# A change to a kernel

A Trainium2 kernel in Tile. Each change is traced through the code before it is run; then its result is given, and at the end why.

## The inputs

From the reference program:

~~~python
D_MODEL = 1024
BATCH = 1
SEQ = 512
DEPTH = 1
PLE_DIM = 256
SSM_WIDTH = D_MODEL // 2
SSM_GROUP = 16
SSM_GROUPS = SSM_WIDTH // SSM_GROUP
SSM_STATE = 64
POOL_WIDTH = D_MODEL // 2
POOL_WINDOWS = (2, 4, 8, 16)
POOL_GROUPS = len(POOL_WINDOWS)
POOL_GROUP_DIM = POOL_WIDTH // POOL_GROUPS
N_BRANCHES = 2
IN_PROJ_WIDTH = SSM_WIDTH + POOL_WIDTH + N_BRANCHES * D_MODEL
N_EXPERTS = 32
TOP_K = 4
D_EXPERT = D_MODEL
SWIGLU_LIMIT = 7.0
SWIGLU_ALPHA = 1.702
EXPERT_BLOCK = 128
LN_EPS = 1e-5
DEEPNORM_ALPHA = (2.0 * DEPTH) ** 0.25
DEEPNORM_BETA = (8.0 * DEPTH) ** -0.25
kernel_name = "hybrid_s5_pool_moe_deepnorm"
~~~

The reference program's inputs, by name, type and shape:

~~~text
x: float32 [1, 512, 1024]
p: float32 [1, 1, 512, 256]
w_in: float32 [1, 1024, 3072]
ssm_lambda_re: float32 [1, 32, 64]
ssm_lambda_im: float32 [1, 32, 64]
ssm_log_step: float32 [1, 32]
ssm_b_re: float32 [1, 32, 64, 16]
ssm_b_im: float32 [1, 32, 64, 16]
ssm_c_re: float32 [1, 32, 16, 64]
ssm_c_im: float32 [1, 32, 16, 64]
ssm_d: float32 [1, 32, 16]
w_glu_val: float32 [1, 512, 1024]
w_glu_gate: float32 [1, 512, 1024]
w_pool_group: float32 [1, 4, 128, 128]
pool_scale: float32 [1, 512]
w_pool_proj: float32 [1, 512, 1024]
w_out: float32 [1, 1024, 1024]
ln1_g: float32 [1, 1024]
ln1_b: float32 [1, 1024]
w_router: float32 [1, 1024, 32]
b_router: float32 [1, 32]
w_gate: float32 [1, 32, 1024, 1024]
b_gate: float32 [1, 32, 1024]
w_up: float32 [1, 32, 1024, 1024]
b_up: float32 [1, 32, 1024]
w_down: float32 [1, 32, 1024, 1024]
b_down: float32 [1, 32, 1024]
w_ple_gate: float32 [1, 1024, 1024]
w_ple_proj: float32 [1, 256, 1024]
ln2_g: float32 [1, 1024]
ln2_b: float32 [1, 1024]
~~~

## The kernel

This version passes the check below. Parts that the changes do not touch are left out, as marked.

~~~python
import math
from contextlib import ExitStack
import numpy as np
import concourse.bacc as _bacc
import concourse.bass as bass
import concourse.tile as tile
from concourse import mybir
from concourse.bass_utils import run_bass_kernel_spmd
from concourse.masks import make_identity
F32 = mybir.dt.float32
F32R = mybir.dt.float32r
BF16 = mybir.dt.bfloat16
I32 = mybir.dt.int32
U32 = mybir.dt.uint32
AF = mybir.ActivationFunctionType
OP = mybir.AluOpType
AX = mybir.AxisListType
PSUM = bass.MemoryType.PSUM
DRAM = bass.MemoryType.DRAM
T, D, E, K = 512, 1024, 32, 4
G, PS, H = 32, 64, 16
SW = 512
GP = G // 2
L, NCH = 4, 128
WINDOWS = (2, 4, 8, 16)
ALPHA = 2.0 ** 0.25
EPS = 1e-5
LIMIT = 7.0
SW_ALPHA = 1.702
# ... lines 30 to 36 stand in the diff
PMAT = (4, 6, 7, 9)
QVEC = (0, 4, 10, 15)
QTAB = (2, 4, 9, 14)
QMAT = (3, 8, 11, 17)
QOUT = (4, 9, 14, 18)
QST = (5, 10, 15, 18)
QY = (8, 13, 17, 23)
def _fl(v):
    return float(np.float32(v))
def layer(tc, x, xT, pT, ssm, ssm_d, log_step, w_in, w_val, w_glg, w_pg, pscale, w_pp, w_out,
          ln1_g, ln1_b, w_r, b_r, w_gate, b_gate, w_up, b_up, w_down, b_down, w_pleg, w_plep,
# ... lines 48 to 50 left out
    with top:
        _layer(top, tc, nc, x, xT, pT, ssm, ssm_d, log_step, w_in, w_val, w_glg, w_pg, pscale, w_pp,
               w_out, ln1_g, ln1_b, w_r, b_r, w_gate, b_gate, w_up, b_up, w_down, b_down, w_pleg,
               w_plep, ln2_g, ln2_b, out, dbg or {})
def _layer(top, tc, nc, x, xT, pT, ssm, ssm_d, log_step, w_in, w_val, w_glg, w_pg, pscale, w_pp,
           w_out, ln1_g, ln1_b, w_r, b_r, w_gate, b_gate, w_up, b_up, w_down, b_down, w_pleg,
           w_plep, ln2_g, ln2_b, out, dbg):
    V = nc.vector
    S = nc.scalar
    P = nc.gpsimd
    TE = nc.tensor
    keep = top.enter_context(tc.tile_pool(name="keep", bufs=1))
    dram = top.enter_context(tc.tile_pool(name="dram", bufs=1, space=DRAM))
    psum = top.enter_context(tc.tile_pool(name="psum", bufs=1, space=PSUM))
    def acc():
        return psum.tile([128, 512], F32, tag="acc", name="acc", bufs=4)
    def sacc():
        return psum.tile([128, 512], F32, tag="ss", name="ss", bufs=2)
    def tps():
        return psum.tile([128, 512], F32, tag="tp", name="tp", bufs=2)
    def bc(ap, parts):
        return bass.AP(tensor=ap.tensor, offset=ap.offset, ap=[[0, parts]] + [list(q) for q in ap.ap])
    fring = {"pool": None}
# ... lines 74 to 79 left out
    def split(v, h, l, lo_eng=None):
        S.copy(h, v)
        (lo_eng or V).tensor_tensor(l, v, h.bitcast(F32), op=OP.subtract)
    def wtile(src, k0, kb, c0, ncol, lo_eng=None):
        v = load_raw(src, k0, kb, c0, ncol)
        hl = []
        for t_ in ("hi", "lo"):
            hl.append(fring["pool"].tile([128, 1024], F32R, tag=t_, name=t_, bufs=fring[t_]).rearrange("p (k c) -> p k c", k=kb))
# ... lines 88 to 90 left out
        TE.matmul(o, lhsT=lh, rhs=rh, start=start, stop=False)
        TE.matmul(o, lhsT=lh, rhs=rl, start=False, stop=False)
        TE.matmul(o, lhsT=ll, rhs=rh, start=False, stop=stop)
    ident = keep.tile([128, 128], F32, name="ident")
    make_identity(nc, ident)
    hd = dram.tile([T, D], F32, name="hd")
    lst = dram.tile([T * E, 4], I32, name="lst")
    acc_d = dram.tile([T, D], F32, name="acc_d")
    tab = dram.tile([N_CAND, 1], I32, name="tab")
    fpool = tc.alloc_tile_pool(name="front", bufs=1, side="right", reuse_waits="tile")
    fring.update(pool=tc.alloc_tile_pool(name="fring", bufs=1, side="right", reuse_waits="tile"), raw=5, hi=4, lo=4)
    mix = tc.alloc_tile_pool(name="mix", bufs=1, side="right", reuse_waits="tile")
    pbr = tc.alloc_tile_pool(name="pbr", bufs=1, side="right", reuse_waits="tile")
    sp = tc.alloc_tile_pool(name="ssm", bufs=1, reuse_waits="tile")
    xa = [[fpool.tile([128, 4, 512], F32R, tag=t_, name=t_, bufs=2) for t_ in ("ahi", "alo")] for _ in range(2)]
    xh = lambda k: xa[k // 4][0][:, k % 4]
    xl = lambda k: xa[k // 4][1][:, k % 4]
    v_u = sp.tile([128, GP, 2, L, H], F32, tag="vz", name="v_u", bufs=1)
    pj = [acc() for _ in range(L)]
    for kk in range(4):
        c_ = slice(2 * (kk % 2), 2 * (kk % 2) + 2)
        if kk == 0:
            rx, rw = (fring["pool"].tile([128, 2, 512], F32, tag="raw", name="raw", bufs=fring["raw"]) for _ in range(2))
            w_ = [fring["pool"].tile([128, 2, 512], F32R, tag=t_, name=t_, bufs=fring[t_]) for t_ in ("hi", "lo")]
# ... lines 115 to 120 left out
        else:
            split(load_raw(xT, 2 * kk, 2, 0, 512), xa[kk // 2][0][:, c_], xa[kk // 2][1][:, c_])
            w_ = wtile(w_in, 2 * kk, 2, 0, 512)
# ... lines 124 to 145 left out
    def ts(o, i, a, op, b=None, op1=None):
        if b is None:
            V.tensor_scalar(o, i, a, None, op0=op)
        else:
            V.tensor_scalar(o, i, a, b, op0=op, op1=op1)
        return o
    def tt(o, a, b, op):
        V.tensor_tensor(o, a, b, op=op)
        return o
    def stt(o, a, s, b, op0, op1):
        V.scalar_tensor_tensor(o, a, s, b, op0=op0, op1=op1)
        return o
# ... lines 158 to 194 left out
    em, ea = new(), new()
# ... lines 196 to 242 left out
    def cmul(ore, oim, ar, ai, br_, bi_, u1, u2, E_=V):
        E_.tensor_tensor(u1, ar, br_, op=OP.mult)
        E_.tensor_tensor(u2, ai, bi_, op=OP.mult)
        E_.tensor_tensor(ore, u1, u2, op=OP.subtract)
        E_.tensor_tensor(u1, ar, bi_, op=OP.mult)
        E_.tensor_tensor(u2, ai, br_, op=OP.mult)
        E_.tensor_tensor(oim, u1, u2, op=OP.add)
    for a_, b_ in ((1, 1), (2, 1), (2, 2)):
        o_ = a_ + b_
# ... lines 252 to 273 left out
    EB = 16
    eb = sp.tile([128, 2, GP, EB], F32, name="eb")
# ... lines 276 to 294 left out
        pt = tps()
# ... lines 296 to 301 left out
        for n0 in m0:
# ... lines 303 to 318 left out
    P.iota(cnt, pattern=[[1, 16]], base=1, channel_multiplier=0, allow_small_or_imprecise_dtypes=True)
# ... lines 320 to 338 left out
    cpy = lambda e: {"P": P.tensor_copy, "S": S.copy, "V": V.tensor_copy}[e]
# ... lines 340 to 342 left out
    def q_vec(hs):
# ... lines 344 to 349 left out
        for ri in range(2):
            for g2 in range(2):
                q_ = slice(g2 * 64, (g2 + 1) * 64)
# ... lines 353 to 357 left out
        for g2 in range(2):
            q_ = slice(g2 * 64, (g2 + 1) * 64)
# ... lines 360 to 377 left out
    def q_mat(hs):
# ... lines 379 to 381 left out
        for ri in range(2):
            wt = sp.tile([128, HG, 128], F32, tag=f"wt{ri}", name=f"wt{ri}", bufs=1)
            pt = tps()
# ... lines 385 to 388 left out
        kp = tps()
# ... lines 390 to 394 left out
        kk_ = sp.tile([32, HG, L, H], F32, tag="kk", name="kk", bufs=1)
# ... lines 396 to 398 left out
    def q_out(hs):
# ... lines 400 to 404 left out
        for ri in range(2):
            for g2 in range(2):
                q_ = slice(g2 * 64, (g2 + 1) * 64)
                cpy(ENG[2])(qm[ri][q_, :, g2], cp[q_, ri, :, 1:5])
    def q_state(hs):
# ... lines 410 to 416 left out
        v4 = lambda o: o.rearrange("p (g c) -> p g c", g=4)
# ... lines 418 to 434 left out
        tt(hre[:, :, 1:], hre[:, :, 1:], zr[:, :, c1], OP.subtract)
        tt(him[:, :, 1:], him[:, :, 1:], zi[:, :, c1], OP.add)
        Q[hs].update(h=(hre, him))
    def q_y(hs):
        hre, him = Q[hs]["h"]
        y_ = sacc()
        for g in range(HG):
            o = y_[:, g * 128:(g + 1) * 128]
# ... lines 443 to 448 left out
        y_ = y_.rearrange("c (g j h) -> c g j h", g=8, j=L)
        CG = 2.0 * math.sqrt(2.0 / math.pi)
        S.activation(z4, y_, AF.Square)
        ts(z4, z4, _fl(CG * 0.044715), OP.mult, _fl(CG), OP.add)
        tt(z4, y_, z4, OP.mult)
        S.activation(z4, z4, AF.Sigmoid)
        tt(z4, y_, z4, OP.mult)
    bp = mix.tile([128, 8, 512], F32, tag="bp", name="bp", bufs=1)
    def ev_gate_b(m, o):
        S.activation(bp[:, m - 16], o, AF.Sigmoid)
    def ev_gate_a(m, o):
        S.activation(ga[:, m - 8], o, AF.Sigmoid)
    def ev_pp(m, o):
# ... lines 462 to 480 stand in the diff
        pu = pus[g]
        src = pu
        sh = 1
        for lv in range(g + 1):
            dst = wa[:, lv % 2]
            V.tensor_copy(dst[:, :sh], src[:, :sh])
            V.tensor_tensor(dst[:, sh:], src[:, sh:], src[:, :512 - sh], op=OP.add)
            src = dst
            sh *= 2
        w_ = WINDOWS[g]
        oth = wa[:, (g + 1) % 2]
        tt(oth[:, :w_], src[:, :w_], cnt[:, :w_], OP.mult)
        tt(pu[:, :w_], oth[:, :w_], pu[:, :w_], OP.subtract)
        stt(pu[:, w_:], src[:, w_:], 1.0 / w_, pu[:, w_:], OP.mult, OP.subtract)
        S.copy(ph[:, 0], pu)
        tt(ph[:, 1], pu, ph[:, 0].bitcast(F32), OP.subtract)
        return ph
    def pool_mat(g, ph):
        pu = pus[g]
        o = tps()
        mm3(o, wgh[:, g], wgl[:, g], ph[:, 0], ph[:, 1], start=True, stop=True)
        S.activation(pu, o, AF.Copy, scale=psc[:, g:g + 1])
        S.copy(mh[:, g], pu)
        tt(ml[:, g], pu, mh[:, g].bitcast(F32), OP.subtract)
    gb_g = chan_major(w_in, 2, [4, 5], xh, xl, ev_gate_b)
    pp_g = chan_major(w_pp, 1, [0, 1], lambda k: mh[:, k], lambda k: ml[:, k], ev_pp)
    ga_g = chan_major(w_in, 2, [2, 3], xh, xl, ev_gate_a)
    PV = {}
    side = {}
    def at(slot, f, *a):
        side.setdefault(slot, []).append((f, a))
# ... lines 512 to 519 left out
    for slot in range(24):
# ... lines 521 to 524 left out
        g_, n_ = ((up_g, 1) if slot < 4 else (gb_g, 1) if slot < 12 else (pp_g, 2) if slot < 16 else (ga_g, 1))
        for _ in range(n_):
# ... lines 527 to 531 left out
    for kk in range(4):
        pt = tps()
# ... lines 534 to 536 left out
        pv = pt.rearrange("p (i c) -> p i c", i=L)
# ... lines 538 to 541 left out
    late = tc.alloc_tile_pool(name="late", bufs=1, reuse_waits="tile")
# ... lines 543 to 545 left out
    for mp in range(4):
        wv = wtile(w_val, 0, 4, mp * 256, 256)
        wg_ = wtile(w_glg, 0, 4, mp * 256, 256)
        for m in range(2):
            c_ = slice(m * 128, (m + 1) * 128)
            ov_, og = acc(), acc()
            for w_, o in ((wg_, og), (wv, ov_)):
                for k in range(4):
                    mm3(o, w_[0][:, k, c_], w_[1][:, k, c_], zhf(k), zlf(k), start=k == 0, stop=k == 3)
            mm = 2 * mp + m
            mo = [q_[:, mm % 4] for q_ in mg[mm // 4]]
            sg = gap.tile([128, 512], F32, tag="sg", name="sg", bufs=2)
            S.activation(sg, og, AF.Sigmoid)
# ... lines 559 to 561 left out
            split(sg, mo[0], mo[1])
    gap.release()
    mix.release()
    mide = tc.alloc_tile_pool(name="mide", bufs=1, side="right", reuse_waits="tile")
    mid = tc.alloc_tile_pool(name="mid", bufs=1, side="right", reuse_waits="tile")
    late2 = tc.alloc_tile_pool(name="late2", bufs=1, reuse_waits="tile")
    if "merged" in dbg:
        dm = dbg["merged"].rearrange("(k p) t -> p k t", p=128)
        for n0 in range(2):
            for m in range(4):
                sg = mid.tile([128, 512], F32, tag="sg", name="sg", bufs=4)
                tt(sg, mg[n0][0][:, m].bitcast(F32), mg[n0][1][:, m].bitcast(F32), OP.add)
                nc.sync.dma_start(dm[:, n0 * 4 + m], sg)
        mid.release()
        mide.release()
        late2.release()
        late.release()
# ... lines 579 to 585 stand in the diff
    pth = mid.tile([128, 2, 512], F32R, name="pth")
    ptl = mid.tile([128, 2, 512], F32R, name="ptl")
    bdn = mid.tile([3 * E, D], F32R, name="bdn")
    wdt = mid.tile([3 * E, T], F32R, name="wdt")
    hTs = [[fpool.tile([128, 4, 512], F32R, tag=t_, name=t_, bufs=2) for t_ in ("ahi", "alo")] for _ in range(2)]
    def bcast_row(pool, src, n, **kw):
        t_ = pool.tile([128, n], F32, **kw)
        nc.sync.dma_start(t_, bc(src, 128))
        return t_
    g1 = bcast_row(mid, ln1_g, D, tag="lng", name="g1", bufs=1)
    b1 = bcast_row(mid, ln1_b, D, tag="lnb", name="b1", bufs=1)
    brt = bcast_row(mide, b_r, E, name="brt")
    wr = fring["pool"].tile([128, 1024], F32, tag="raw", name="raw", bufs=fring["raw"])[:, :8 * E].rearrange("p (k e) -> p k e", k=8)
    nc.sync.dma_start(wr, w_r.rearrange("(k p) e -> p k e", p=128))
    wr2 = mide.tile([128, 8, 2, E], F32R, name="wr2")
    split(wr, wr2[:, :, 0], wr2[:, :, 1])
    w3 = mide.tile([128, 4, 3, E], F32R, name="w3")
    bdr = fring["pool"].tile([128, 1024], F32, tag="raw", name="raw", bufs=fring["raw"])
    for r_ in range(3):
        nc.sync.dma_start(bdr[r_ * E:(r_ + 1) * E], b_down)
    S.copy(bdn, bdr[:3 * E])
    tt(bdn[2 * E:], bdr[2 * E:3 * E], bdn[2 * E:].bitcast(F32), OP.subtract)
    xgs = [late.tile([128, D], F32, name=f"xg{i}") for i in range(2)]
    for v_ in xgs:
        P.memset(v_, 0.0)
    def ln_stats(rs):
        n_ = len(rs)
        pool, m_, t_, bufs = (late, 2, "ln", 2) if n_ < 3 else (mlow, 4, "l4", 1)
        st, mv, wk, iv_ = (pool.tile([128, *sh], dt_, tag=t_ + x_, name=t_ + x_, bufs=bufs) for sh, dt_, x_ in
                           (((m_, 2, 6), F32, "st"), ((m_, 2), F32, "mv"), ((6, m_), F32, "wk"), ((2, m_), I32, "i")))
# ... lines 616 to 620 left out
        v_, u_ = wk[:, 0, :n_], wk[:, 1, :n_]
# ... lines 622 to 624 left out
        y_ = iv_[:, 1, :n_].bitcast(F32)
        for i in range(3):
# ... lines 627 to 630 left out
            y_ = z_
# ... lines 632 to 635 left out
    def layer_norm(r, g_, b_, o):
        _, mv, y_ = ln_stats([r])
# ... lines 638 to 640 left out
    P.iota(ie, pattern=[[1, E]], base=0, channel_multiplier=0, allow_small_or_imprecise_dtypes=True)
# ... lines 642 to 646 left out
    one = mide.tile([128, 128], BF16, name="one")
    P.memset(one, 1.0)
    P.affine_select(out=tri, in_=one, pattern=[[1, 128]], compare_op=OP.is_gt, fill=0.0, base=0,
                    channel_multiplier=-1)
    mkz = mide.tile([128, 7, E], BF16, name="mkz")
    P.memset(mkz, 0.0)
    mk = mkz[:, 3:]
# ... lines 654 to 662 left out
    def route_mm():
        po = tps()
        for k in range(8):
            parts = [(po[:2 * E], wr2[:, k].rearrange("p a e -> p (a e)"), 0), (po[:E], wr2[:, k, 0], 1)]
# ... lines 667 to 671 left out
    def route_vec():
        pt = tps()
        for t_ in range(4):
            TE.transpose(pt[:, t_ * 64:(t_ + 1) * 64], RT["lt"][:, t_ * 128:(t_ + 1) * 128], ident[:2 * E, :2 * E])
        pv = pt[:, :256].rearrange("p (t a e) -> p t a e", t=4, a=2)
# ... lines 677 to 681 left out
        for t_ in range(4):
# ... lines 683 to 712 left out
        V.tensor_reduce(rk, o2, axis=AX.X, op=OP.add)
        stt(ri, rk, float(E), ixf, OP.mult, OP.add)
        scat = []
        for t_ in range(4):
            for k in range(K):
                q_ = P.indirect_dma_start(out=lst, out_offset=bass.IndirectOffsetOnAxis(ap=ri[:, t_, k:k + 1], axis=0),
# ... lines 719 to 728 left out
    def route_w():
        pt = tps()
        for t_ in range(4):
            TE.transpose(pt[:3 * E, t_ * 128:(t_ + 1) * 128], RT["w3"][:, t_].rearrange("p r e -> p (r e)").bitcast(F32), ident)
        S.copy(wdt, pt[:3 * E])
    WO, POS = {}, {}
# ... lines 735 to 737 left out
    def wout_mm(n0, i, t_):
        c_ = slice(t_ * 128, (t_ + 1) * 128)
        po, w_ = POS[n0], WO[n0]
# ... lines 741 to 746 left out
    def wout_x(n0, t_):
        xt = mid.tile([128, 512], F32, tag="sg", name="xt", bufs=4)
# ... lines 749 to 755 left out
    def ln_T(t_):
        c_ = slice(t_ * 128, (t_ + 1) * 128)
        for q4 in range(2):
            pt = tps()
# ... lines 760 to 762 left out
            pv = pt.rearrange("p (k c) -> p k c", k=4)
            split(pv, hTs[q4][0][:, :, c_], hTs[q4][1][:, :, c_])
    PW = {}
    def ple_w(n0):
        PW[n0] = [wtile(w_pleg, 2 * i, 2, n0 * 512, 512, P if n0 == 0 and i in (1,) else None) for i in range(4)]
    def ple_g(n0, t_):
        c_ = slice(t_ * 128, (t_ + 1) * 128)
        w_ = PW[n0]
        o = acc()
        order = (2, 3, 4, 5, 0, 1, 6, 7)
        for kx in order:
            hh, hl_ = (q_[:, kx % 4, c_] for q_ in hTs[kx // 4])
# ... lines 775 to 786 left out
    def ple_p(n0, t_, o):
        wp = PW["p", n0]
        c_ = slice(t_ * 128, (t_ + 1) * 128)
# ... lines 790 to 799 left out
        TE.matmul(o, lhsT=wdt[:, t_ * 128:(t_ + 1) * 128], rhs=bdn[:, n0 * 512:(n0 + 1) * 512], start=True, stop=True)
# ... lines 801 to 808 left out
        for t_ in range(4):
            wout_mm(0, i, t_)
    for t_ in range(4):
        wout_x(0, t_)
    wout_w(1)
    for t_ in range(4):
# ... lines 815 to 829 left out
    def raw_tile(dt_=F32):
        pool, tag, bufs = ring[rn[0] % RAWS]
        rn[0] += 1
        return pool.tile([128, 2, D], dt_, tag=tag, name="eraw", bufs=bufs)
    ring = [(late, "eraw", 5)] * 5
    pre_raw = []
    for n in range(len(ring)):
        r = raw_tile()
        nc.sync.dma_start(r, (w_gate, w_up)[n // 4][0].rearrange("(p k) c -> p k c", k=8)[:, 2 * (n % 4):2 * (n % 4) + 2])
# ... lines 839 to 852 stand in the diff
                             bounds_check=T - 1, oob_is_err=False)
    ple_g(0, 3)
    cn = mide.tile([128, 4, 3, E], BF16, name="cn")
    for r_ in range(3):
        V.tensor_copy(cn[:, :, r_], mk)
    NC_ = N_CAND
    cps = tps()[:NC_, :2]
    ones2 = one[:, 0:2]
    for t_ in range(4):
        TE.matmul(cps, lhsT=cn[:, t_].rearrange("p r e -> p (r e)"), rhs=ones2, start=t_ == 0, stop=t_ == 3)
    bi = mide.tile([128, 4], F32, name="bi")
    for r_ in range(3):
        V.memset(bi[r_ * E:(r_ + 1) * E, 0:1], 128.0 * (r_ + 1))
    ov = mide.tile([128, 2], BF16, name="ov")
    V.tensor_scalar(ov[:NC_], cps, bi[:NC_, 0:1], None, op0=OP.is_gt)
# ... lines 868 to 873 stand in the diff
    V.tensor_copy(bx[:NC_, 0:1], bi[:NC_, 1:2])
    V.tensor_copy(bx[:1, 2:3], pps[:1, 256:257])
    P.iota(bx[:NC_, 1:2], pattern=[[0, 1]], base=E, channel_multiplier=1)
    ple_wp(0)
    for t_ in range(4):
        ple_p(0, t_, sacc())
# ... lines 880 to 883 left out
    og = [acc() for _ in range(4)]
    order = (0, 1, 2, 3)
    for i in order:
# ... lines 887 to 893 left out
        if i == order[3]:
            for t_ in range(4):
                ple_p(1, t_, (tps if t_ < 2 else sacc)())
        for t_ in range(4):
            c_ = slice(t_ * 128, (t_ + 1) * 128)
            w2 = PW[1][i]
            for k in range(2):
                kx = 2 * i + k
                hh, hl_ = (q_[:, kx % 4, c_] for q_ in hTs[kx // 4])
                st, sp_ = i == order[0] and k == 0, i == order[3] and k == 1
                TE.matmul(og[t_], lhsT=hh, rhs=w2[0][:, k], start=st, stop=False)
                TE.matmul(og[t_], lhsT=hh, rhs=w2[1][:, k], start=False, stop=False)
                TE.matmul(og[t_], lhsT=hl_, rhs=w2[0][:, k], start=False, stop=sp_)
            if i == order[3]:
                gl = mid.tile([128, 512], F32, tag="sg", name="gl", bufs=4)
                S.activation(gl, og[t_], AF.Sigmoid)
                PW[1, t_] = gl
    for t_ in range(4):
        ple_mul(1, t_)
        base_out(1, t_)
    if "base" in dbg:
        for t_ in range(4):
            nc.sync.dma_start(dbg["base"][t_ * 128:(t_ + 1) * 128], hq[t_])
        nc.sync.dma_start(dbg["ls"], ls.rearrange("p e w -> p (e w)").bitcast(F32))
        mid.release()
        mide.release()
        late2.release()
        late.release()
        fring["pool"].release()
        fpool.release()
        return
    mid.release()
# ... lines 926 to 969 stand in the diff
        return g_
    def g_sig(g_):
        s_ = mlow.tile([128, 512], F32, tag="s", name="s", bufs=2)
        S.activation(s_, g_, AF.Sigmoid, scale=_fl(SW_ALPHA))
        return s_
    def u_clip(pu_):
# ... lines 976 to 1047 stand in the diff
        io = raw_tile()
        tk = mlow.tile([128, 2], F32, tag="nm", name="tk", bufs=2)
        V.tensor_copy(tk[:, 0:1], ls[:, E - 1, 0:1])
        P.iota(io[:, 0, :T], pattern=[[1, T]], base=0, channel_multiplier=0, allow_small_or_imprecise_dtypes=True)
        ts(oh[:, 0, :T], io[:, 0, :T], tk[:, 0:1], OP.is_equal)
        return {"oh": oh[:, 0, :T]}
    def tail_load(fin):
        fin["r"] = []
        for i in range(2):
            r2_ = raw_tile()
            for j in range(2):
                t_ = 2 * i + j
                nc.sync.dma_start(r2_[:, j], acc_d[t_ * 128:(t_ + 1) * 128])
                fin["r"].append(r2_[:, j])
        return load_gb()
    def tail(fin, gb):
        e = E - 1
        po = {}
        def combine(t_):
            po[t_] = [f_() for f_ in ((acc, acc), (sacc, sacc), (tps, tps), (acc, acc))[t_]]
            for n0 in range(2):
                c_ = slice(n0 * 512, (n0 + 1) * 512)
                if t_ % 2 == 0:
                    TE.matmul(po[t_][n0], lhsT=ident, rhs=fin["r"][t_][:, c_], start=True, stop=False)
                for i in range(2):
                    TE.matmul(po[t_][n0], lhsT=fin["oh"][:, t_ * 128:(t_ + 1) * 128], rhs=yh[:, i, c_],
                              start=t_ % 2 == 1 and i == 0, stop=i == 1)
        y_ = y_tile()
        yh = raw_tile(F32R)
        for n0 in range(2):
            c_ = slice(n0 * 512, (n0 + 1) * 512)
            y_out(y_, PY[e][n0], n0, ls[:, e])
            split(y_[:, c_], yh[:, 0, c_], yh[:, 1, c_])
        for t_ in range(4):
            combine(t_)
        scatter(y_, ls[:, e])
# ... lines 1084 to 1090 left out
        nm, mv, y_ = ln_stats([lambda t_=t_: row(t_) for t_ in range(4)])
        def post(t_):
            v_ = [fin["r"][t_][:, n0 * 512:(n0 + 1) * 512] for n0 in range(2)]
            g_, b_ = ([gb[:, i, n0 * 512:(n0 + 1) * 512] for n0 in range(2)] for i in range(2))
            S.activation(v_[1], po[t_][1], AF.Identity, bias=nm[:, t_:t_ + 1], scale=y_[:, t_:t_ + 1])
            P.tensor_tensor(v_[1], v_[1], g_[1], op=OP.mult)
            stt(v_[0], po[t_][0], mv[:, t_, 0:1], g_[0], OP.subtract, OP.mult)
            stt(v_[0], v_[0], y_[:, t_:t_ + 1], b_[0], OP.mult, OP.add)
            put = lambda n0: nc.sync.dma_start(out[0, t_ * 128:(t_ + 1) * 128, n0 * 512:(n0 + 1) * 512], v_[n0])
            put(0)
            return lambda: (tt(v_[1], v_[1], b_[1], OP.add), put(1))
        last = post(0)
        for t_ in range(1, 4):
            nxt = post(t_)
# ... lines 1105 to 1118 stand in the diff
            nc.sync.dma_start(gb[:, i], bc(v, 128))
        return gb
    with tc.manual_schedule():
# ... lines 1122 to 1130 stand in the diff
        P.indirect_dma_start(out=tab, out_offset=bass.IndirectOffsetOnAxis(ap=bx[:NC_, 0:1], axis=0),
                             in_=bx[:NC_, 1:2], in_offset=None, bounds_check=NC_ - 1, oob_is_err=False)
        n = 0
        for e in range(E + 1):
# ... lines 1135 to 1149 stand in the diff
                if here:
                    _, m_, q_, _ = seq[n]
# ... lines 1152 to 1162 stand in the diff
        rs = []
        for i in range(2):
            r2_ = raw_tile()
            for j in range(2):
                t_ = 2 * i + j
                nc.sync.dma_start(r2_[:, j], acc_d[t_ * 128:(t_ + 1) * 128])
                rs.append(r2_[:, j])
        for i in range(2):
            nm, mv, y_ = ln_stats(rs[2 * i:2 * i + 2])
            for j in range(2):
                t_ = 2 * i + j
                r_ = rs[t_]
                S.activation(r_, r_, AF.Identity, bias=nm[:, j:j + 1], scale=y_[:, j:j + 1])
                (P if j == 0 else V).tensor_tensor(r_, r_, gb[:, 0], op=OP.mult)
                V.tensor_tensor(r_, r_, gb[:, 1], op=OP.add)
                nc.sync.dma_start(out[0, t_ * 128:(t_ + 1) * 128], r_)
    nb_ = nc.values_load(bx[0:1, 2:3], min_val=0, max_val=N_CAND)
    with tc.For_i(0, nb_, 1) as it:
        te = mlow.tile([1, 1], I32, tag="te", name="te", bufs=1)
        nc.sync.dma_start(te, tab[bass.ds(it, 1), :])
        code = nc.values_load(te[0:1, 0:1], min_val=E, max_val=E + N_CAND - 1)
        ev, blk = code % E, code // E
        lt = mlow.tile([128, 4], I32, tag="lt", name="lt", bufs=1)
# ... lines 1186 to 1230 stand in the diff
    late.release()
_ORDER = ("x", "xT", "pT", "ssm", "ssm_d", "log_step", "w_in", "w_glu_val", "w_glu_gate", "w_pool_group",
          "pool_scale", "w_pool_proj", "w_out", "ln1_g", "ln1_b", "w_router", "b_router", "w_gate", "b_gate",
          "w_up", "b_up", "w_down", "b_down", "w_ple_gate", "w_ple_proj", "ln2_g", "ln2_b")
def _lay_out(inp):
    c = np.ascontiguousarray
    a = {k: np.asarray(v) for k, v in inp.items()}
    r = {}
    x = a["x"].reshape(T, D)
    r["x"], r["xT"] = c(x), c(x.T)
    r["pT"] = c(a["p"].reshape(T, -1).T)
    lam = [a[f"ssm_lambda_{s}"].reshape(GP, 2, PS).transpose(1, 2, 0).reshape(128, GP) for s in ("re", "im")]
    b = [a[f"ssm_b_{s}"].reshape(GP, 2, PS, H).transpose(1, 2, 0, 3).reshape(128, GP * H) for s in ("re", "im")]
    cc = [a[f"ssm_c_{s}"].reshape(GP, 2, H, PS).transpose(1, 3, 0, 2).reshape(128, GP * H) for s in ("re", "im")]
    r["ssm"] = c(np.concatenate(lam + b + cc, axis=1))
    r["ssm_d"] = c(a["ssm_d"].reshape(GP, 2, H).transpose(1, 2, 0).reshape(2 * H, GP))
    r["log_step"] = c(a["ssm_log_step"].reshape(G))
    r["pool_scale"] = c(a["pool_scale"].reshape(4, 128).T)
    for k in ("w_in", "w_glu_val", "w_glu_gate", "w_pool_group", "w_pool_proj", "w_out", "ln1_g", "ln1_b",
              "w_router", "b_router", "w_gate", "b_gate", "w_up", "b_up", "w_down", "b_down", "w_ple_gate",
# ... lines 1251 to 1253 left out
def kernel(**inputs):
# ... lines 1255 to 1258 left out
    out = nc.dram_tensor("out_0_dram", (1, T, D), F32, kind="ExternalOutput").ap()
# ... lines 1260 to 1263 left out
~~~

## The check

Each version is built for the chip and then run in the instruction-level simulator with its race detector on. The run must end, and the outputs must be finite and agree with the reference within bounds. A version can fail by a data race, a semaphore race, a deadlock, NaN or inf, wrong values, a read of memory that it has not written, or a refusal by the build. The simulator fills memory that was never written with NaN and refuses most reads of bytes that still belong to an earlier tile. Tile gives a tile its slot at its first write; tiles of one tag take their slots in the order in which the code first writes them, while other ready work may be reordered; a deadlock over slots is found when the kernel is built.

## Change 1, to the kernel above

~~~diff
--- before.py
+++ after.py
@@ -30,7 +30,8 @@
 OOB = 100000
 MAGIC = 1.5 * 2.0 ** 23
 N_CAND = 96
-RAWS = 11
+RAWS = 16
+NB = 4
 EBUF = 2
 ENG = 'SSSVP'
 PVEC = (4, 5, 7, 9)
@@ -462,19 +463,30 @@
         tt(bp[:, m], o, bp[:, m], OP.mult)
     st = {}
     def setup_late():
-        bgu = st["bgu"] = late.tile([4 * E, D], F32R, name="bgu")
-        sel = st["sel"] = late.tile([4 * E, 2, E], F32R, name="sel")
-        oner = st["oner"] = late.tile([1, 128], F32R, name="oner")
-        i4 = ident.rearrange("p (m a e) -> p m a e", m=2, a=2)
-        tt(sel, i4[:, :, 0], i4[:, :, 1], OP.add)
-        V.tensor_copy(oner, sel[0:1, 0, 0:1].bitcast(F32).to_broadcast([1, 128]))
-        brw = fring["pool"].tile([128, 1024], F32, tag="raw", name="raw", bufs=fring["raw"])
-        for i in range(4):
-            nc.sync.dma_start(brw[i * E:(i + 1) * E], (b_gate, b_up)[i // 2])
-        S.copy(bgu, brw)
-        for i in (1, 3):
-            q_ = slice(i * E, (i + 1) * E)
-            tt(bgu[q_], brw[q_], bgu[q_].bitcast(F32), OP.subtract)
+        btab = st["btab"] = late.tile([128, 2, 2, 256], F32R, name="btab")
+        sel = st["sel"] = late.tile([128, 16, NB], F32, name="sel")
+        one4 = st["one4"] = late.tile([1, NB, 128], F32R, name="one4")
+        jc = st["jc"] = late.tile([128, 1], F32, name="jc")
+        i2 = ident.rearrange("p (e j a) -> p e j a", e=16, a=2)
+        tt(sel, i2[:, :, :, 0], i2[:, :, :, 1], OP.add)
+        V.memset(one4.bitcast(F32), 0.0)
+        for j in range(NB):
+            V.tensor_copy(one4[:, j, j * 32:(j + 1) * 32], sel[0:1, 0, 0:1].to_broadcast([1, 32]))
+            V.memset(jc[j * 32:(j + 1) * 32], float(j))
+        odd = late.tile([128, 1], F32, name="odd")
+        V.tensor_reduce(odd, ident.rearrange("p (q a) -> p a q", a=2)[:, 1], axis=AX.X, op=OP.add)
+        ts(odd, odd, -1.0, OP.mult)
+        brw, bhi = (fring["pool"].tile([128, 1024], F32, tag="raw", name="raw", bufs=fring["raw"]) for _ in range(2))
+        v4 = brw.rearrange("r (m h c) -> r m h c", m=2, h=2)
+        for m_, b_ in enumerate((b_gate, b_up)):
+            for h_ in range(2):
+                for e_ in range(16):
+                    nc.sync.dma_start(v4[e_ * 8:(e_ + 1) * 8, m_, h_],
+                                      bass.AP(tensor=b_.tensor, offset=b_.offset + (h_ * 16 + e_) * D,
+                                              ap=[[256, NB], [0, 2], [1, 256]]))
+        bh_ = fring["pool"].tile([128, 1024], F32R, tag="hi", name="bhi", bufs=fring["hi"])
+        S.copy(bh_, brw)
+        stt(btab.rearrange("r m h c -> r (m h c)"), bh_.bitcast(F32), odd, brw, OP.mult, OP.add)
     def pool_vec(g):
         wa = pbr.tile([128, 2, 512], F32, tag="wa", name="wa", bufs=1)
         ph = pbr.tile([128, 2, 512], F32R, tag="ph", name="ph", bufs=1)
@@ -579,7 +591,7 @@
         fring["pool"].release()
         fpool.release()
         return
-    bgu, sel, oner = st["bgu"], st["sel"], st["oner"]
+    btab, sel, one4, jc = (st[k] for k in ("btab", "sel", "one4", "jc"))
     hq = [mid.tile([128, D], F32, name=f"h{t_}") for t_ in (3, 2, 1, 0)][::-1]
     for t_, n_, b_ in (("sg", 512, 4), ("lng", D, 1), ("lnb", D, 1)):
         mid.tile([128, n_], F32, tag=t_, name=t_, bufs=b_)
@@ -839,14 +851,20 @@
         pre_raw.append(r)
     ls = late.tile([128, E, 4], I32, name="ls")
     P.dma_start(ls.rearrange("p e w -> p (e w)"), lst[:128 * E].rearrange("(s e) w -> s (e w)", e=E))
-    def half_T(src, hl, q_):
+    ls4 = late.tile([128, NB, E, 4], I32, name="ls4")
+    for j in range(NB):
+        P.dma_start(ls4[j * 32:(j + 1) * 32].rearrange("s b e w -> s b (e w)"),
+                    lst[:128 * E].rearrange("(b s e) w -> s b (e w)", s=32, e=E))
+    ix4 = late.tile([128, NB, E], I32, name="ix4")
+    ts(ix4, ls4[:, :, :, 0], float(NB), OP.mult, jc, OP.add)
+    def half_T(src, o_, q_):
         pt = tps()
         for i in range(4):
             k = 4 * q_ + i
             TE.transpose(pt[:, i * 128:(i + 1) * 128], src[:, k * 128:(k + 1) * 128], ident)
-        split(pt.rearrange("p (k c) -> p k c", k=4), hl[0][:, 4 * q_:4 * q_ + 4], hl[1][:, 4 * q_:4 * q_ + 4])
-    def x_tiles():
-        return [px.tile([128, 8, 128], F32R, tag=t_, name=t_, bufs=2) for t_ in ("xh", "xl")]
+        S.copy(o_[:, 4 * q_:4 * q_ + 4], pt.rearrange("p (k c) -> p k c", k=4))
+    def x_tile():
+        return px.tile([128, 8, 128], F32, tag="xt", name="xt", bufs=2)
     def gather(xg, lst_):
         P.indirect_dma_start(out=xg, out_offset=None, in_=hd,
                              in_offset=bass.IndirectOffsetOnAxis(ap=lst_[:, 0:1], axis=0),
@@ -868,6 +886,10 @@
     pps = tps()
     TE.matmul(pps[:NC_, 0:2], lhsT=tri[:NC_, :NC_], rhs=ov[:NC_], start=True, stop=True)
     TE.matmul(pps[:1, 256:258], lhsT=one[:NC_, 0:1], rhs=ov[:NC_], start=True, stop=True)
+    for t_ in range(4):
+        TE.matmul(pps[:1, 320:320 + E], lhsT=one[:, 0:1], rhs=mk[:, t_], start=t_ == 0, stop=t_ == 3)
+    cnt_e = late.tile([1, E], I32, name="cnt_e")
+    V.tensor_copy(cnt_e, pps[:1, 320:320 + E])
     V.tensor_scalar(bi[:NC_, 1:2], ov[:NC_, 0:1], -1e6, 1e6, op0=OP.mult, op1=OP.add)
     tt(bi[:NC_, 1:2], pps[:NC_, 0:1], bi[:NC_, 1:2], OP.add)
     bx = late.tile([128, 4], I32, name="bx")
@@ -926,44 +948,76 @@
     mide.release()
     fring["pool"].release()
     fpool.release()
-    mtop, rg, rf, rd, rc, rb, ra, ea, mo, px, eb, mz, mlow = pools = [
+    mtop, rg, rf, rd, rc, rb, ra, re_, px, mz, mlow = pools = [
         tc.alloc_tile_pool(name=n_, bufs=1, side="right", reuse_waits="tile")
-        for n_ in ("mtop", "rg", "rf", "rd", "rc", "rb", "ra", "ea", "mo", "px", "eb", "mz", "mlow")]
-    ring += [(p_, "eraw", 1) for p_ in (ra, rb, rd, rg, rc, rf)]
-    for p_, sh, dt_, tag, bufs in ((mtop, [128, 2, D], F32R, "elo", 3),
-                                   (mo, [128, 8, 128], F32R, "hl", 1), (mz, [128, 8, 128], F32R, "hh", 1),
-                                   (mz, [128, 512], F32, "g", 2), (mz, [128, D], F32, "y", 1), (mz, [128, D], F32, "u2", 1),
+        for n_ in ("mtop", "rg", "rf", "rd", "rc", "rb", "ra", "re", "px", "mz", "mlow")]
+    ring += [(p_, "eraw", 1) for p_ in (ra, rb, rd, rg, rc, rf, re_)] + [(mtop, "eraw", 4)] * 4
+    for p_, sh, dt_, tag, bufs in ((mz, [128, NB, 2, 128], F32, "ht", 2),
+                                   (mz, [128, 128], F32R, "sel", 2), (mz, [128, 512], F32, "g", 2), (mz, [128, D], F32, "y", 2), (mz, [128, D], F32, "u2", 2),
                                    (mlow, [128, 512], F32, "s", 2),
                                    (mlow, [128, 512], F32, "u", 2), (mlow, [128, 2], F32, "nm", 2),
-                                   (mlow, [128, 4], I32, "lt", 1), (mlow, [1, 1], I32, "te", 1),
-                                   (mtop, [128, 2, D], F32R, "ehi", 1)):
+                                   (mlow, [128, 4], I32, "lt", 1), (mlow, [128, NB, 4], I32, "lt4", 1),
+                                   (mlow, [128, NB], I32, "lx4", 1), (mlow, [1, 1], I32, "te", 1)):
         p_.tile(sh, dt_, tag=tag, name=tag, bufs=bufs)
-    hn, hpools = [0], [ea, eb, mtop]
-    def hi_tile(sh=(128, 2, D)):
-        pool = hpools[hn[0] % len(hpools)]
-        hn[0] += 1
-        return pool.tile([*sh], F32R, tag="ehi", name="ehi", bufs=1)
-    def split_tile(r, parts=False):
-        hi = hi_tile()
-        lo = mtop.tile([128, 2, D], F32R, tag="elo", name="elo", bufs=3)
-        if parts:
-            for i in range(2):
-                split(r[:, i], hi[:, i], lo[:, i])
-        else:
-            split(r, hi, lo)
-        return hi, lo
-    def mm_tile(os, a, w_, q_, last, half=False):
-        for kk, n0 in [(i % 2, i // 2) if half else (i // 2, i % 2) for i in range(4)]:
-            k = 2 * q_ + kk
-            c_ = slice(n0 * 512, (n0 + 1) * 512)
-            TE.matmul(os[n0], lhsT=a[0][:, k], rhs=w_[0][:, kk, c_], start=k == 0, stop=False)
-            TE.matmul(os[n0], lhsT=a[0][:, k], rhs=w_[1][:, kk, c_], start=False, stop=False)
-            TE.matmul(os[n0], lhsT=a[1][:, k], rhs=w_[0][:, kk, c_], start=False, stop=last and k == 7)
-    def h_tiles():
-        return [p_.tile([128, 8, 128], F32R, tag=t_, name=t_, bufs=1) for p_, t_ in ((mz, "hh"), (mo, "hl"))]
+    def mm_blk(os, xt, w_, q_, b, first):
+        for kk in range(2):
+            for j in range(4):
+                x_ = xt[:, 2 * q_ + kk, b * 32:(b + 1) * 32] if first is None else xt[:, b, kk, q_ * 32:(q_ + 1) * 32]
+                TE.matmul(os[b // 2][j * 32:(j + 1) * 32, b % 2 * 256:b % 2 * 256 + 256], lhsT=x_,
+                          rhs=w_[:, kk, j * 256:(j + 1) * 256], start=first is True and b % 2 == 0 and kk == 0,
+                          stop=q_ == 3 and kk == 1, skip_group_check=True)
+    def mm_tile(os, xt, w_, q_, down, pre=None, n_=None, fill=None):
+        first = q_ == 0 if down else None
+        for g_ in range(2):
+            def body(bs):
+                for b in bs:
+                    mm_blk(os, xt, w_, q_, b, first)
+            if g_ == 0 or n_ is None:
+                if pre and q_ == 0:
+                    pre(os[g_])
+                body((2 * g_, 2 * g_ + 1))
+            else:
+                if fill and q_ == 0:
+                    fill(os[1])
+                with tc.If(n_ > 64):
+                    if pre and q_ == 0:
+                        pre(os[1])
+                    body((2,))
+                    with tc.If(n_ > 96):
+                        body((3,))
+    def mm_rows(os, ht, w_, q_):
+        for n0 in range(2):
+            for kk in range(2):
+                TE.matmul(os[n0], lhsT=ht[:, 2 * q_ + kk], rhs=w_[:, kk, n0 * 512:(n0 + 1) * 512],
+                          start=q_ == 0 and kk == 0, stop=q_ == 3 and kk == 1)
+    def h_tile():
+        return mz.tile([128, NB, 2, 128], F32, tag="ht", name="ht", bufs=2)
+    def h_T(u2, ht, g_):
+        pt = tps()
+        for i in range(4):
+            TE.transpose(pt[:, i * 128:(i + 1) * 128], u2[:, (4 * g_ + i) * 128:(4 * g_ + i + 1) * 128], ident)
+        S.copy(ht[:, 2 * g_:2 * g_ + 2], pt.rearrange("p (b u c) -> p b u c", b=2, u=2))
+    def h_T_rows(u2, ht, g_):
+        pt = tps()
+        for i in range(4):
+            TE.transpose(pt[:, i * 128:(i + 1) * 128], u2[:, (4 * g_ + i) * 128:(4 * g_ + i + 1) * 128], ident)
+        for i in range(2):
+            b = 2 * g_ + i
+            S.copy(ht.rearrange("p (j u) c -> p u j c", u=2)[:, :, :, b * 32:(b + 1) * 32],
+                   pt[:, i * 256:(i + 1) * 256].rearrange("p (u j s) -> p u j s", u=2, j=4))
     def scatter(y_, lst_):
         P.indirect_dma_start(out=acc_d, out_offset=bass.IndirectOffsetOnAxis(ap=lst_[:, 0:1], axis=0), in_=y_,
                              in_offset=None, bounds_check=T - 1, oob_is_err=False, compute_op=OP.add)
+    def scatter4(y_, ix_):
+        prev = []
+        for b in range(NB):
+            q_ = P.indirect_dma_start(out=acc_d.rearrange("t (j c) -> (t j) c", j=4),
+                                      out_offset=bass.IndirectOffsetOnAxis(ap=ix_[b], axis=0),
+                                      in_=y_[:, b * 256:(b + 1) * 256], in_offset=None, bounds_check=4 * T - 1,
+                                      oob_is_err=False, compute_op=OP.add)
+            for o_ in prev:
+                tc.declare_no_dep(q_.ins, o_.ins, reason="the slots of an expert are tokens of their own")
+            prev.append(q_)
     def g_min(pg):
         g_ = mz.tile([128, 512], F32, tag="g", name="g", bufs=2)
         ts(g_, pg, LIMIT, OP.min)
@@ -976,72 +1030,72 @@
         u_ = mlow.tile([128, 512], F32, tag="u", name="u", bufs=2)
         ts(u_, pu_, LIMIT, OP.min, -LIMIT, OP.max)
         return u_
-    def h_mul(u2, g_, s_, n0):
-        pv = u2.rearrange("t (k p) -> t p k", k=8)[:, n0 * 64:(n0 + 1) * 64]
-        P.tensor_tensor(pv, g_.rearrange("t (p k) -> t p k", k=8), s_.rearrange("t (p k) -> t p k", k=8), op=OP.mult)
+    def glu(u2, n0, u_, g_):
+        stt(u2[:, n0 * 512:(n0 + 1) * 512], u_, 1.0, g_, OP.add, OP.mult)
     def u2_tile():
-        return mz.tile([128, D], F32, tag="u2", name="u2", bufs=1)
+        return mz.tile([128, D], F32, tag="u2", name="u2", bufs=2)
     def y_out(y_, py, n0, lst_):
         S.activation(y_[:, n0 * 512:(n0 + 1) * 512], py, AF.Copy, scale=lst_[:, 2:3].bitcast(F32))
+    def y_out4(y_, py, b, w_):
+        c_ = slice(b % 2 * 256, b % 2 * 256 + 256)
+        S.activation(y_[:, b * 256:(b + 1) * 256], py[b // 2][:, c_], AF.Copy, scale=w_.bitcast(F32))
     def y_tile():
-        return mz.tile([128, D], F32, tag="y", name="y", bufs=1)
-    def bias_e(o, m_, n0, e):
-        TE.matmul(o, lhsT=sel[:, m_, e:e + 1].to_broadcast([4 * E, 128]), rhs=bgu[:, n0 * 512:(n0 + 1) * 512],
-                  start=False, stop=True)
-    def raw_load(src, q_):
+        return mz.tile([128, D], F32, tag="y", name="y", bufs=2)
+    def sel_e(e):
+        t_ = mz.tile([128, 128], F32R, tag="sel", name="sel_e", bufs=2)
+        V.tensor_copy(t_.rearrange("p (j s) -> p j s", j=NB), sel[:, e % 16, :, None].to_broadcast([128, NB, 32]))
+        return t_
+    def bias_e(m_, e):
+        def f(o):
+            TE.matmul(o, lhsT=SL[e],
+                      rhs=btab[:, m_, e // 16, None, :].to_broadcast([128, 2, 256]), start=True, stop=False,
+                      skip_group_check=True)
+        return f
+    def raw_load(src, q_, down):
         r = raw_tile()
-        nc.sync.dma_start(r, src.rearrange("(p k) c -> p k c", k=8)[:, 2 * q_:2 * q_ + 2])
+        v = src.rearrange("(k p) c -> p k c", p=128) if down else src.rearrange("(p k) c -> p k c", k=8)
+        nc.sync.dma_start(r, v[:, 2 * q_:2 * q_ + 2])
         return r
     seq = []
     for e in range(E + 1):
         for m_ in range(3):
             if (m_ < 2 and e < E) or (m_ == 2 and e > 0):
                 seq += [(e, m_, q_, (w_gate, w_up)[m_][e] if m_ < 2 else w_down[e - 1]) for q_ in range(4)]
-    raws, split_, OH, X, HT, GS, SS, US, U2, PG, PU, PY, YT = ({} for _ in range(13))
+    raws, X, HT, GS, SS, U2, PG, PU, PY, YT, CN, SL = ({} for _ in range(12))
     for n, r in enumerate(pre_raw):
         raws[n] = r
     NR = RAWS
     def do_load(n):
         if n < len(seq) and n not in raws:
-            raws[n] = raw_load(seq[n][3], seq[n][2])
-    def do_split(n):
-        if n < len(seq):
-            split_[n] = split_tile(raws.pop(n), n >= len(seq) - 2)
-            do_load(n + NR)
+            raws[n] = raw_load(seq[n][3], seq[n][2], seq[n][1] == 2)
     def hooks(e, s):
         if s in (0, 1) and e >= 2:
             if s == 0:
                 YT[e - 2] = y_tile()
-            y_out(YT[e - 2], PY[e - 2][s], s, ls[:, e - 2])
+            for b in (2 * s, 2 * s + 1):
+                y_out4(YT[e - 2], PY[e - 2], b, ls4[:, b, e - 2, 2:3])
         if s == 2 and e >= 2:
-            scatter(YT.pop(e - 2), ls[:, e - 2])
-        if 1 <= e < E:
-            p = e - 1
-            if s == 0:
-                stt(GS[p][1], US[p][1], 1.0, GS[p][1], OP.add, OP.mult)
-                U2[p] = u2_tile()
-                for n0 in range(2):
-                    h_mul(U2[p], GS[p][n0], SS[p][n0], n0)
-            if s in (3, 4):
-                if s == 3:
-                    HT[p] = h_tiles()
-                half_T(U2[p], HT[p], s - 3)
+            scatter4(YT.pop(e - 2), [ix4[:, b, e - 2:e - 1] for b in range(NB)])
+        if 1 <= e and s in (1, 2):
+            if s == 1:
+                HT[e - 1] = h_tile() if e < E else x_tile()
+            (h_T if e < E else h_T_rows)(U2[e - 1], HT[e - 1], s - 1)
         if e < E:
-            if s in (5, 6):
-                GS.setdefault(e, []).append(g_min(PG[e][s - 5]))
+            if s in (4, 5):
+                GS.setdefault(e, []).append(g_min(PG[e][s - 4]))
+                SS.setdefault(e, []).append(g_sig(GS[e][s - 4]))
             if s in (6, 7):
-                SS.setdefault(e, []).append(g_sig(GS[e][s - 6]))
-                if e == E - 1:
-                    P.tensor_tensor(GS[e][s - 6], GS[e][s - 6], SS[e][s - 6], op=OP.mult)
-            if s in (8, 9) and e < E - 1:
-                US.setdefault(e, []).append(u_clip(PU[e][s - 8]))
-            if s == 11 and e < E - 1:
-                stt(GS[e][0], US[e][0], 1.0, GS[e][0], OP.add, OP.mult)
+                tt(GS[e][s - 6], GS[e][s - 6], SS[e][s - 6], OP.mult)
+            if s in (8, 9):
+                if s == 8:
+                    U2[e] = u2_tile()
+                glu(U2[e], s - 8, u_clip(PU[e][s - 8]), GS[e][s - 8])
             if s == 1 and e + 1 < E:
+                SL[e + 1] = sel_e(e + 1)
                 gather(xgs[(e + 1) % 2], ls[:, e + 1])
             if s in (7, 9) and e + 1 < E:
                 if s == 7:
-                    X[e + 1] = x_tiles()
+                    X[e + 1] = x_tile()
                 half_T(xgs[(e + 1) % 2], X[e + 1], (s - 7) // 2)
     def tail_prep():
         oh = raw_tile(F32R)
@@ -1105,14 +1159,6 @@
             last()
             last = nxt
         last()
-    def last_glu(e):
-        U2[e] = u2_tile()
-        kp = lambda v: v.rearrange("t (p k) -> t p k", k=8)
-        for n0 in range(2):
-            US.setdefault(e, []).append(u_clip(PU[e][n0]))
-        for n0 in range(2):
-            stt(U2[e].rearrange("t (k p) -> t p k", k=8)[:, n0 * 64:(n0 + 1) * 64], kp(US[e][n0]), 1.0, kp(GS[e][n0]),
-                OP.add, OP.mult)
     def load_gb():
         gb = raw_tile()
         for i, v in enumerate((ln2_g, ln2_b)):
@@ -1122,9 +1168,9 @@
         for n in range(NR):
             do_load(n)
         gather(xgs[0], ls[:, 0])
-        X[0] = x_tiles()
-        for i in range(2):
-            do_split(i)
+        PB = [[acc(), acc()], [acc(), acc()], [sacc(), sacc()]]
+        X[0] = x_tile()
+        SL[0] = sel_e(0)
         for i in range(2):
             half_T(xgs[0], X[0], i)
         P.iota(bx[:NC_, 1:2], pattern=[[0, 1]], base=E, channel_multiplier=1)
@@ -1135,15 +1181,9 @@
             for s in range(12):
                 if e == E - 1 and s == 9:
                     fin = tail_prep()
-                if e == E - 1 and s == 8:
-                    last_glu(e)
-                if e == E - 1 and s == 10:
-                    HT[e] = x_tiles()
-                    for q_ in range(2):
-                        half_T(U2[e], HT[e], q_)
+                if e < E and s == 0:
+                    CN[e] = TE.value_load(cnt_e[0:1, e:e + 1])
                 here = n < len(seq) and seq[n][0] == e and 4 * seq[n][1] + seq[n][2] == s
-                if here:
-                    do_split(n + 2)
                 hooks(e, s)
                 if e == E and s == 2:
                     gb = tail_load(fin)
@@ -1152,11 +1192,14 @@
                     st_ = (PG, PU, PY)[m_]
                     k_ = e if m_ < 2 else e - 1
                     if q_ == 0:
-                        st_[k_] = [acc(), acc()] if m_ < 2 or k_ == E - 1 else [sacc(), sacc()]
-                    mm_tile(st_[k_], X[e] if m_ < 2 else HT[k_], split_.pop(n), q_, m_ == 2, n == len(seq) - 1)
-                    if q_ == 3 and m_ < 2:
-                        for n0 in range(2):
-                            bias_e(st_[k_][n0], m_, n0, e)
+                        st_[k_] = [acc(), acc()] if k_ == E - 1 and m_ == 2 else PB[m_]
+                    w_ = raws.pop(n)
+                    if m_ == 2 and k_ == E - 1:
+                        mm_rows(st_[k_], HT[k_], w_, q_)
+                    else:
+                        mm_tile(st_[k_], X[e] if m_ < 2 else HT[k_], w_, q_, m_ == 2, bias_e(m_, e) if m_ < 2 else None, CN[k_],
+                                bias_e(0, 0) if k_ == 0 else None)
+                    do_load(n + NR)
                     n += 1
         tail(fin, gb)
     def finish(gb):
@@ -1186,45 +1229,52 @@
         nc.sync.dma_start(lt, lst.rearrange("(b s e) w -> b s e w", s=128, e=E)[bass.ds(blk, 1), :, bass.ds(ev, 1), :]
                           .rearrange("b s e w -> s (b e w)"))
         wv = [w_.rearrange("e k c -> (e k) c")[bass.ds(ev * D, D), :] for w_ in (w_gate, w_up, w_down)]
-        br0 = rg.tile([1, 2 * D], F32, tag="eraw", name="br0", bufs=1)
+        lt4 = mlow.tile([128, NB, 4], I32, tag="lt4", name="lt4", bufs=1)
+        for j in range(NB):
+            nc.sync.dma_start(lt4[j * 32:(j + 1) * 32],
+                              lst.rearrange("(k b s e) w -> k b s e w", b=NB, s=32, e=E)[bass.ds(blk, 1), :, :, bass.ds(ev, 1), :]
+                              .rearrange("k b s e w -> s (k b) (e w)"))
+        lx4 = mlow.tile([128, NB], I32, tag="lx4", name="lx4", bufs=1)
+        ts(lx4, lt4[:, :, 0], float(NB), OP.mult, jc, OP.add)
+        br0 = raw_tile()[0:1].rearrange("p m c -> p (m c)")
         nc.sync.dma_start(br0[:, :D], b_gate[bass.ds(ev, 1), :])
         nc.sync.dma_start(br0[:, D:], b_up[bass.ds(ev, 1), :])
-        bh = hpools.pop(1).tile([1, 2 * D], F32R, tag="ehi", name="bh", bufs=1)
-        bl = mtop.tile([1, 2 * D], F32R, tag="elo", name="bl", bufs=3)
+        bh, bl = (raw_tile(F32R)[0:1].rearrange("p m c -> p (m c)") for _ in range(2))
         split(br0, bh, bl)
-        def bias(o, c0):
-            TE.matmul(o, lhsT=oner, rhs=bh[:, c0:c0 + 512], start=False, stop=False)
-            TE.matmul(o, lhsT=oner, rhs=bl[:, c0:c0 + 512], start=False, stop=True)
-        xg = raw_tile()[:, 0]
+        def bias(m_):
+            def f(o):
+                for j in range(NB):
+                    for i, v in enumerate((bh, bl)):
+                        TE.matmul(o, lhsT=one4[:, j],
+                                  rhs=v[:, None, m_ * D + j * 256:m_ * D + (j + 1) * 256].to_broadcast([1, 2, 256]),
+                                  start=j == 0 and i == 0, stop=False, skip_group_check=True)
+            return f
+        xg = xgs[0]
         P.memset(xg, 0.0)
         gather(xg, lt)
-        xt_, ht_ = x_tiles(), h_tiles()
+        xt_, ht_ = x_tile(), h_tile()
         for q_ in range(2):
             half_T(xg, xt_, q_)
         pp = []
         for m_ in range(2):
             os = [acc(), acc()]
             for q_ in range(4):
-                mm_tile(os, xt_, split_tile(raw_load(wv[m_], q_)), q_, False)
-            for n0 in range(2):
-                bias(os[n0], m_ * D + n0 * 512)
+                mm_tile(os, xt_, raw_load(wv[m_], q_, False), q_, False, bias(m_))
             pp.append(os)
         u2 = u2_tile()
         for n0 in range(2):
             g_ = g_min(pp[0][n0])
-            s_ = g_sig(g_)
-            u_ = u_clip(pp[1][n0])
-            stt(g_, u_, 1.0, g_, OP.add, OP.mult)
-            h_mul(u2, g_, s_, n0)
-        for q_ in range(2):
-            half_T(u2, ht_, q_)
+            tt(g_, g_, g_sig(g_), OP.mult)
+            glu(u2, n0, u_clip(pp[1][n0]), g_)
+        for g_ in range(2):
+            h_T(u2, ht_, g_)
         os = [sacc(), sacc()]
         for q_ in range(4):
-            mm_tile(os, ht_, split_tile(raw_load(wv[2], q_)), q_, True)
+            mm_tile(os, ht_, raw_load(wv[2], q_, True), q_, True)
         y_ = y_tile()
-        for n0 in range(2):
-            y_out(y_, os[n0], n0, lt)
-        scatter(y_, lt)
+        for b in range(NB):
+            y_out4(y_, os, b, lt4[:, b, 2:3])
+        scatter4(y_, [lx4[:, b:b + 1] for b in range(NB)])
         finish(load_gb())
     for p_ in pools[::-1] + [late2]:
         p_.release()
~~~

### Trace

1. The hunks in order.
- Constants: `RAWS` 11 to 16, new `NB = 4`.
- `setup_late`: `bgu`, `oner` give way to `btab` (F32R), `sel` [128,16,4] F32, `one4` (F32R), `jc`, `odd`; 64 bias DMAs into `brw`; `bhi` ("raw") and `bh_` ("hi") in `fring`.
- Unpacking of `st` under the new names.
- `ls4`, `ix4` in `late`; `half_T` copies to one F32 tile; `x_tile`, tag "xt", 2 slots.
- Four matmuls into `pps[:1, 320:352]`; `cnt_e` I32.
- Pools: `ea`, `mo`, `eb` out, `re` in; ring of 5+7+4; tags "ht", "sel", "lt4", "lx4"; "y" and "u2" get 2 slots; `mm_blk`, `mm_tile` with `tc.If`, `mm_rows`, `h_T`, `h_T_rows`, `scatter4`.
- `glu`, `y_out4`, `sel_e`, `bias_e`, `raw_load(down)`; `hooks` retimed.
- `last_glu` removed.
- `PB`: four "acc" tiles and two "ss" tiles held across experts; `SL[0]`.
- `CN[e] = TE.value_load(...)`; `do_split` removed.
- Main call: `mm_rows` for the last down projection, else `mm_tile`; `do_load(n + NR)`.
- Dynamic loop: `lt4`, `lx4`, `bias(m_)`, `xg = xgs[0]`, `scatter4`.

2. Ring count: `[(late, "eraw", 5)] * 5` plus 7 single pools plus `[(mtop, "eraw", 4)] * 4` is 16, equal to `RAWS`. Consistent.

3. Does every byte of `brw` get written? `v4[e_*8:(e_+1)*8, m_, h_]` for e_ 0..15 covers partitions 0..127, and m_, h_ cover 4×256 columns. The source `[[256,4],[0,2],[1,256]]` gives row e_*8+2j+a the chunk j of expert h_*16+e_; a repeating source is allowed per the Trainium skill, "DMA: Bandwidth & Descriptors". `btab = bh_*odd + brw`: even rows hold the raw value (`odd` 0), odd rows hold raw minus hi (`odd` −1). `sel[p,e,j]` is 1 for p = 8e+2j and 8e+2j+1, so `bias_e` sums both rows and places chunk j on partitions 32j..32j+31. The layout matches `mm_blk`.

4. `bhi` is declared with tag "raw" and never written; a slot comes at first write, so it takes none.

5. `V.memset(one4.bitcast(F32), 0.0)` then `V.tensor_copy(one4[:, j, ...])` write a tile declared F32R, read as `lhsT=one4[:, j]` in the dynamic loop. All 4×128 elements are written before that read. Whether an F32 write may feed an F32R matmul operand, the Trainium skill does not say.

6. PSUM `pps`: the new group opens with `start=t_ == 0` after the two earlier single matmuls have closed. The start clears bits, not data, so columns 0:2 and 256:257 survive for their later VectorE reads. Same-bank reads and writes are serialised by Tile.

7. `ix4 = ls4[...,0]*4 + jc`: token 511, j=3 gives 2047 = `4*T-1`, in bounds; an entry of `OOB` gives at least 400000, skipped, exact in fp32. `ls4[j*32+s, b]` is slot 32b+s, matching PSUM partition 32j+s, column block b.

8. `mm_blk` operands, q_=0, b=0, j=3: out `os[0][96:128, 0:256]`, `lhsT` [128,32], `rhs` [128,256]. All are plain F32, output starts 0/32/64/96, which the Trainium skill, "TensorE: Matmul & The Clock Gate", lists as column-tile positions. 256 columns fit a bank. Legal.

9. Accumulation flags. Gate and up: `first` is None, so every `mm_blk` start is False; `pre(os[g_])` at q_=0 starts the bank over all 128 partitions and 512 columns. Down: `first is True and b % 2 == 0 and kk == 0` starts per quadrant j for b=0; b=1 lands on columns 256:512 whose bits that start cleared, so it overwrites at kk=0 and adds afterwards. For q_>0 `first` is False, not None, so the `ht` indexing holds. `h_T`: column block 4g+i = 2b+u of `u2`, transposed to partition c, free (j,s); feature is 256j+128u+c, and `(k p)` rows with k = 2q_+kk give j=q_, u=kk. Correct.

10. Gate row order: weights load as `(p k)`, so partition p, slice k is feature 8p+k, while `half_T` transposes `src[:, k*128:(k+1)*128]`. Both lines predate the change, so the match rests on the write of `hd`, which is left out.

11. Skipped blocks. The mean count is 512×4/32 = 64, so both `If` outcomes are likely. With `n_ <= 64`, `os[1]` is not written for that expert, yet `g_min(PG[e][1])` and `y_out4` read it. `fill` writes `os[1]` unconditionally when `k_ == 0`: e=0 for gate and up, and e=1, m_=2 for `PB[2][1]`. First reads see written bytes, later ones finite stale values; the rows of b=2,3 scatter to indices that rely on `lst` holding `OOB`, an initialisation that is left out. With 64 < n_ <= 96 the down block b=3 stays stale, equally unused.

12. Could the fill on `PB[2][1]` leak? If `CN[0] > 64`, b=2 starts each quadrant and clears the bits, and b=3 overwrites. Closed by the `start=` line of `mm_blk`.

13. Timing of `hooks`. Slots s 0-3 are gate, 4-7 up, 8-11 down of e−1. `g_min` at s=4,5 follows gate; `u_clip` at 8,9 follows up; `y_out4` of e−2 at s=0,1 follows the down of iteration e−1 and precedes the overwrite at s=8. `U2[e]` is complete at s=9, transposed at s=1,2 of e+1. Tag "sel", 2 slots: `SL[1]` takes the second slot at e=0, s=1.

14. Is `SL[0]` released in time? `SL[2]` is written at e=1, s=1, the third "sel" tile, and needs the slot of `SL[0]`. The call passes `bias_e(0, 0) if k_ == 0`; for e=1, m_=2, `k_ = e - 1 = 0`, so `fill(os[1])` at e=1, s=8 reads `SL[0]`. `SL[0]` lives until then; `SL[1]` lives through e=1, s=4 (up bias, the later read inside `If`). `SL[2]` therefore waits for a release at s=4 or s=8 of e=1.

15. Does that wait close a cycle? Under `tc.manual_schedule()` the VectorE copy for `SL[2]` stands at e=1, s=1. It waits on TensorE instructions at s=4 or s=8. On VectorE it follows `glu` of e=0 (s=8,9), so `h_T` at s=1,2 is free. TensorE before the s=4 bias needs: gate of e=1, whose banks were read by `g_min` in e=0; `PU` banks, read by `u_clip` in e=0. The s=4 release needs no later VectorE work, apart from the `If` block boundaries. If the slot is the one of `SL[0]`, TensorE must reach s=8: up matmuls, `half_T` at s=7 (a "tp" slot freed by ScalarE; ScalarE first runs `g_sig` at s=4,5, which needs `g_min` on VectorE behind the blocked copy). The s=7 transpose reuses the bank of `h_T` at s=1, whose copy precedes `g_sig`; the fill at s=8 needs `y_out4` only from e≥2. The down matmuls before the fill need `HT[0]`, copied at s=1,2. No instruction-level cycle.

16. The slot must still be assigned at the write. In program order, at e=1, s=1 both slots are held and their last readers are not yet issued. Each `tc.If` is scheduled as a discrete unit, with nothing interleaved across it. The copy for `SL[2]` sits in the straight-line block before the `If` of e=1, s=1, while the last read of `SL[1]` is inside the `If` at s=4 and that of `SL[0]` follows the `If` at s=7. The block cannot finish without a free slot, and no slot frees before later blocks run. `sel_e(e+1)` for other e is fine: at e=0 only `SL[0]` is live, and at e≥2 `SL[e-1]` is dead.

17. Remaining places: `PB` holds "acc" slots until the last up read at e=31, s=9, before `[acc(), acc()]` at e=32, s=8. `scatter4` indices are unique per expert. The space total cannot be formed.

18. Forecast. The extended life of `SL[0]` makes three "sel" tiles live on two slots across `If` boundaries, a deadlock over slots found at build. A refusal over the F32 write to `one4` or over space is possible but rests on nothing printed, so the deadlock ranks first.

Verdict before the run: it deadlocks (chance of passing: 14 in 100).

### Result

The version passed the check. It also gave the right result on a Trainium2 chip.

## Why change 1 passed

A near version read memory that it had not written, or went out of bounds:

~~~text
RuntimeError: Attempt to read data for psum tensor acc_3472 (id: 134) accessed memory that's potentially conflicting with
  - acc_3199 (line 67, 
~~~

From that version to this one:

~~~diff
--- before.py
+++ after.py
@@ -967,5 +967,5 @@
                           rhs=w_[:, kk, j * 256:(j + 1) * 256], start=first is True and b % 2 == 0 and kk == 0,
                           stop=q_ == 3 and kk == 1, skip_group_check=True)
-    def mm_tile(os, xt, w_, q_, down, pre=None, n_=None):
+    def mm_tile(os, xt, w_, q_, down, pre=None, n_=None, fill=None):
         first = q_ == 0 if down else None
         for g_ in range(2):
@@ -978,4 +978,6 @@
                 body((2 * g_, 2 * g_ + 1))
             else:
+                if fill and q_ == 0:
+                    fill(os[1])
                 with tc.If(n_ > 64):
                     if pre and q_ == 0:
@@ -1167,4 +1169,5 @@
             do_load(n)
         gather(xgs[0], ls[:, 0])
+        PB = [[acc(), acc()], [acc(), acc()], [sacc(), sacc()]]
         X[0] = x_tile()
         SL[0] = sel_e(0)
@@ -1190,10 +1193,11 @@
                     k_ = e if m_ < 2 else e - 1
                     if q_ == 0:
-                        st_[k_] = [acc(), acc()] if m_ < 2 or k_ == E - 1 else [sacc(), sacc()]
+                        st_[k_] = [acc(), acc()] if k_ == E - 1 and m_ == 2 else PB[m_]
                     w_ = raws.pop(n)
                     if m_ == 2 and k_ == E - 1:
                         mm_rows(st_[k_], HT[k_], w_, q_)
                     else:
-                        mm_tile(st_[k_], X[e] if m_ < 2 else HT[k_], w_, q_, m_ == 2, bias_e(m_, e) if m_ < 2 else None, CN[k_])
+                        mm_tile(st_[k_], X[e] if m_ < 2 else HT[k_], w_, q_, m_ == 2, bias_e(m_, e) if m_ < 2 else None, CN[k_],
+                                bias_e(0, 0) if k_ == 0 else None)
                     do_load(n + NR)
                     n += 1
~~~

The weak point is the second PSUM bank `os[1]`. It is written under `tc.If(n_ > 64)` but read unconditionally by `g_min(PG[e][s - 4])`, `u_clip` and `y_out4`. With a mean of 512×4/32 = 64 tokens per expert, the write is likely skipped often.

The near version drew new tiles per expert: `[acc(), acc()] if m_ < 2 or k_ == E - 1`. A skipped `If` left the new tile unwritten. Its message names a read of `acc_3472` in conflict with `acc_3199`: bytes that still belong to an earlier tile, which the check refuses. The reader is likely `g_min` or `u_clip` on `os[1]`, since the last down projection on "acc" goes through the unconditional `mm_rows`.

Two lines close this. `PB = [[acc(), acc()], [acc(), acc()], [sacc(), sacc()]]` keeps one tile per bank across the experts, so stale bytes stay under the reader's own name. `fill(os[1])` stands before the `If` and, for `k_ == 0`, writes all 128 partitions × 512 columns once per pair. No run of a version with only one of the two is shown.

The stale rows should never reach `acc_d`: `scatter4` has `bounds_check=4 * T - 1, oob_is_err=False`, with the initialisation of `lst` left out. The chip run gave the right result; no chip run of the near version is shown.

The trace in hindsight. Step 16 went wrong: "The block cannot finish without a free slot, and no slot frees before later blocks run." It took each `tc.If` as a barrier for all engines. The code shows the condition coming from `TE.value_load` and the bodies holding only `TE.matmul`, so the VectorE copy in `sel_e` likely waits past those blocks. How the builder placed it is not printed; the build found no deadlock.

Step 15 had already ended "No instruction-level cycle": the release of `SL[1]` at e=1, s=4 needs no later VectorE work. The overlap in step 14 is real, but "needs the slot of `SL[0]`" was not shown; that step itself allows the s=4 release.

Step 11 found `fill` but never named `PB` as what keeps stale reads under one tile name. Step 3 calls the even rows raw, although `btab` is F32R. The side suspicions, `one4` and space, drew no refusal.

To carry over. When a PSUM write moves under `tc.If` while its readers stay outside, check that the tile keeps one name across trips and gets an unconditional first write. Forecast a slot deadlock only after tracing a cycle from the waiting write to the release it needs, not from a count of tiles against `bufs`.
